# A change to a kernel

A Trainium2 kernel in Tile for eight cores. Each change is traced through the code before it is run; then its result is given, and at the end why.

## The inputs

From the reference program:

~~~python
D_MODEL = 1024
BATCH = 1
SEQ = 1024
DEPTH = 1
BRANCH_WIDTH = D_MODEL // 2
HEAD_DIM = 64
N_BRANCH = 4
CONV_WIDTH_A = BRANCH_WIDTH
CONV_K = 3
NSA_HEADS = BRANCH_WIDTH // HEAD_DIM
NSA_KV_GROUPS = 2
NSA_REP = NSA_HEADS // NSA_KV_GROUPS
NSA_WIDTH = NSA_HEADS * HEAD_DIM
KV_WIDTH = NSA_KV_GROUPS * HEAD_DIM
CMP_BLOCK = 32
CMP_STRIDE = 16
SLC_BLOCK = 64
SLC_TOPN = 16
WIN = 512
Q_BLOCK = 128
NEG = -1e30
FORCE = 1e6
POOL_WINDOWS = (2, 4, 8, 16)
POOL_GROUPS = len(POOL_WINDOWS)
POOL_GROUP_DIM = BRANCH_WIDTH // POOL_GROUPS
POOL_WIDTH = BRANCH_WIDTH
SGU_CHUNK = 128
SGU_GROUPS = 4
SGU_WIDTH = BRANCH_WIDTH
SGU_GROUP_DIM = SGU_WIDTH // SGU_GROUPS
D_FF = 2816
FF_CONV_K = 3
RMS_EPS = 1e-6
IN_SPLITS = (CONV_WIDTH_A, CONV_WIDTH_A, CONV_WIDTH_A, NSA_WIDTH, 6 * KV_WIDTH, 3 * NSA_HEADS,
             POOL_WIDTH, 2 * SGU_WIDTH, N_BRANCH * D_MODEL)
N_IN = sum(IN_SPLITS)
kernel_name = 'hybrid_gated_parallel_mixer'
_drawn_inputs = setup_float32
def setup_float32(seed: int = 0) -> dict:
    key = jax.random.key(0)
    k = jax.random.split(key, 20)
    f32 = jnp.float32
    nrm = lambda kk, shape: jax.random.normal(kk, shape, f32)
    L = DEPTH
    return {
        'x': nrm(k[0], (BATCH, SEQ, D_MODEL)),
        'norm1_g': 1.0 + 0.1 * nrm(k[1], (L, D_MODEL)),
        'w_in': nrm(k[2], (L, D_MODEL, N_IN)) * D_MODEL ** -0.5,
        'conv_a_w': nrm(k[3], (L, CONV_K, CONV_WIDTH_A)) * CONV_K ** -0.5,
        'qk_norm_g': 1.0 + 0.1 * nrm(k[4], (L, 4, HEAD_DIM)),
        'cmp_pe': 0.5 * nrm(k[5], (L, 2, CMP_BLOCK, HEAD_DIM)),
        'cmp_w1': nrm(k[6], (L, 2, CMP_BLOCK * HEAD_DIM, HEAD_DIM)) * (CMP_BLOCK * HEAD_DIM) ** -0.5,
        'cmp_w2': nrm(k[7], (L, 2, HEAD_DIM, HEAD_DIM)) * HEAD_DIM ** -0.5,
        'pool_w': nrm(k[8], (L, POOL_GROUPS, POOL_GROUP_DIM, POOL_GROUP_DIM)) * POOL_GROUP_DIM ** -0.5,
        'pool_scale': 1.0 + 0.1 * nrm(k[9], (L, POOL_WIDTH)),
        'sgu_norm_g': 1.0 + 0.1 * nrm(k[10], (L, SGU_WIDTH)),
        'sgu_w': nrm(k[11], (L, SGU_GROUPS, SGU_CHUNK, SGU_CHUNK)) * SGU_CHUNK ** -0.5,
        'sgu_b': 1.0 + 0.1 * nrm(k[12], (L, SGU_GROUPS, SGU_CHUNK)),
        'w_branch': nrm(k[13], (L, N_BRANCH, BRANCH_WIDTH, D_MODEL)) * BRANCH_WIDTH ** -0.5,
        'w_o': nrm(k[14], (L, D_MODEL, D_MODEL)) * D_MODEL ** -0.5,
        'norm2_g': 1.0 + 0.1 * nrm(k[15], (L, D_MODEL)),
        'w_up': nrm(k[16], (L, D_MODEL, 2 * D_FF)) * D_MODEL ** -0.5,
        'conv_ff_w': nrm(k[17], (L, FF_CONV_K, D_FF)) * FF_CONV_K ** -0.5,
        'w_down': nrm(k[18], (L, D_FF, D_MODEL)) * D_FF ** -0.5,
    }
def setup_float32(seed=0):
    import zlib
    import numpy as np
    out = dict(_drawn_inputs(seed))
    spreads = {}
    factors = {'qk_norm_g': 8.0, 'sgu_norm_g': 2.76}
    for name, (base, spread) in spreads.items():
        noise = np.random.default_rng([zlib.crc32(name.encode()), seed]).standard_normal(out[name].shape)
        drawn = base * np.exp(spread * noise) if base else spread * noise
        out[name] = __import__('jax').numpy.asarray(drawn.astype(out[name].dtype))
    for name, factor in factors.items():
        out[name] = (out[name] * factor).astype(out[name].dtype)
    return out
def setup_inputs():
    return {k: jnp.asarray(v).astype(jnp.bfloat16) for k, v in setup_float32(0).items()}
~~~

## The kernel

This version passes the check below. Parts that the changes do not touch are left out, as marked.

~~~python
import ml_dtypes
import numpy as np
from contextlib import ExitStack
from concourse import bass, mybir
F32 = mybir.dt.float32
BF = mybir.dt.bfloat16
ACT = mybir.ActivationFunctionType
OP = mybir.AluOpType
AX = mybir.AxisListType
GROUPS = [list(range(8))]
NEG = -1e30
def input_shard_spec():
    c = ("core_a", "core_b", "hbm")
    return {"conv_ff_w": (None, None, c), "conv_a_w": (None, None, c)}
def _consts():
    p = np.arange(128)[:, None]
    f = np.arange(128)[None, :]
    ident = (p == f).astype(np.float32)
    mu = np.where(f > p, NEG, 0.0)
    mut = np.where(p > f, NEG, 0.0)
    me = np.where(f <= p, NEG, 0.0)
    met = np.where(p <= f, NEG, 0.0)
# ... lines 23 to 40 left out
def kernel(tc, ins, outs):
    nc = tc.nc
    out = outs[0]
    V, S, PE, PL = nc.vector, nc.scalar, nc.tensor, nc.gpsimd
# ... lines 45 to 47 left out
    d_main = nc.inline_tensor(bf(main_np), name="c_main")
# ... lines 49 to 51 left out
    pid = nc.sync.partition_id()
    x2d = ins["x"][0]
    w_in = ins["w_in"][0]
# ... lines 55 to 58 left out
    def dma(o, i, eng=None, chain=0, after=None):
        ins_ = (eng or nc.sync).dma_start(out=o, in_=i)
        if after is not None:
            tc.add_manual_dep(ins_.ins, after.ins.name, dep, reason="behind the exchange")
        if chain:
            if len(wq) >= chain:
                tc.add_manual_dep(ins_.ins, wq[-chain].ins.name, dep, reason="throttle")
            wq.append(ins_)
        return ins_
    CH = 3
    with ExitStack() as es:
        cst = es.enter_context(tc.sbuf_pool(name="cst", bufs=1))
        wp = es.enter_context(tc.sbuf_pool(name="wp", bufs=14))
        p1 = ExitStack()
        wk = p1.enter_context(tc.sbuf_pool(name="wk", bufs=1))
# ... lines 74 to 76 left out
        def mmt(nm="mm"):
            return pp.tile([128, 512], F32, name=nm, tag="mm", bufs=6)
        def tpt(nm="tp"):
            return pp.tile([128, 1024], BF, name=nm, tag="tp", bufs=1)
        xt = cst.tile([128, 1024], BF, name="xt")
        ident = cst.tile([128, 128], BF, name="ident")
        prg = cst.tile([8, 128], BF, name="prg")
        g1t = cst.tile([128, 8], F32, name="g1t")
        dma(prg[:], ins["norm1_g"][0].rearrange("(k p) -> k p", p=128), eng=nc.scalar)
        dma(ident[:], d_ident[:, :], eng=nc.scalar)
        dma(xt[:], x2d[bass.ds(pid * 128, 128), :])
        prow = cst.tile([64, 128], BF, name="prow")
        prf = cst.tile([128, 64], F32, name="prf")
        V.memset(prow[:], 0.0)
        mhalf = cst.tile([128, 8], F32, name="mhalf")
        PL.memset(mhalf[:], -0.5)
        def whalf(nm):
            return wp.tile([128, 2048], BF, name=nm, tag="W")
        def wcols(nm, c0, n):
            r = []
            for u in range(2):
                v_ = whalf("%s_%d" % (nm, u))[:, 0:4 * n].rearrange("p (k n) -> p k n", k=4)
                dma(v_, w_in[512 * u:512 * u + 512, bass.ds(c0, n) if not isinstance(c0, int) else slice(c0, c0 + n)].rearrange("(k p) n -> p k n", p=128), chain=CH)
                r += [v_[:, k, :] for k in range(4)]
            return r
        w_kva = wcols("w_kva", 2048, 512)
        w_kvb = wcols("w_kvb", 2560, 280)
        w_q = wcols("w_q", 1536, 512)
        for r0, src in ((8, ins["norm2_g"][0].rearrange("(k p) -> k p", p=128)),
                        (16, ins["sgu_norm_g"][0].rearrange("(k p) -> k p", p=128)),
                        (20, ins["pool_scale"][0].rearrange("(k p) -> k p", p=128))):
            dma(prow[r0:r0 + src.shape[0], :], src)
        dma(prow[32:36, 0:64], ins["qk_norm_g"][0])
        for u in range(2):
            dma(prow[36:39, 64 * u:64 * u + 64], ins["conv_a_w"][0])
        aux = cst.tile([128, 28], F32, name="aux")
        dma(aux[:], d_aux[bass.ds(pid * 128, 128), :])
        anyv = aux[:, 0:8]
        R1 = cst.tile([128, 8, 262], BF, name="R1")
        R2 = cst.tile([128, 8, 384], BF, name="R2")
        H = cst.tile([128, 8, 8, 128], BF, name="H")
        TG = cst.tile([128, 8, 4, 128], BF, name="TG")
        ACr = cst.tile([128, 8, 128], BF, name="ACr")
        OB = cst.tile([128, 8, 64], BF, name="OB")
        KC = cst.tile([67, 128], BF, name="KC")
        RX = R1[0:2, :, 0:128]
        ARs = [R2[:, :, 128 * a:128 * a + 128] for a in range(3)]
        cc1 = es.enter_context(tc.collective(
            replica_groups=GROUPS, shared_outs=[R1[:], R2[:], H[:], TG[:], ACr[:], OB[:]], sems=15))
        dma(R2[64:67, :, :], d_krows[:, :].rearrange("a (r f) -> a r f", r=8))
        dma(KC[64:67, :], d_kc[:, :])
        def xchg(cc, i, dst, src, acq, **kw):
            inc = cc.remote_dma_broadcast_einops(dst, src, remote_sem=cc.sems[i], **kw)
            cc.wait_inc(cc.sems[i], inc, acquire=acq)
        A2A = dict(rearrange="R p S f -> S p R f")
        AG = dict(repeat="R p f -> S p R f")
        w1bd = wk.tile([128, 32, 128], BF, name="w1bd", tag="Pm0")
        V.memset(w1bd[0:64, :, 64:128], 0.0)
        PL.memset(w1bd[64:128, :, 0:64], 0.0)
        wac = cst.tile([128, 8, 5, 64], BF, name="wac")
        for i, c0 in enumerate((512, 1024, 0, 2840)):
            dma(wac[:, :, i, :], w_in[:, bass.ds(pid * 64 + c0, 64)].rearrange("(k p) n -> p k n", p=128))
        PL.tensor_copy(wac[:, :, 4, :], wac[:, :, 2, :])
        cmain = cst.tile([128, 5 * 128 + 512 + 1024], BF, name="cmain")
        dma(cmain[:, 0:640], d_main[:, 0:640])
        MU, MUT, ME, MET, TRIL = [cmain[:, i * 128:(i + 1) * 128] for i in range(5)]
        MC = cmain[:, 640:1152].rearrange("p (i n) -> p i n", i=8)
        MCT = cmain[:, 1152:2176]
        pe_n = cst.tile([32, 2, 64], BF, name="pe_n")
        dma(pe_n[:], ins["cmp_pe"][0].rearrange("j l d -> l j d"))
        w2t = cst.tile([128, 128], BF, name="w2t")
        V.memset(w2t[:], 0.0)
        for j in range(2):
            dma(w2t[64 * j:64 * j + 64, 64 * j:64 * j + 64], ins["cmp_w2"][0, j])
        order = [0, 2, 3, 1]
        tp = tpt()
        PE.transpose(tp[:, 0:8], prg[:], ident[0:8, 0:8])
        V.tensor_copy(g1t[:], tp[:, 0:8])
        g1 = g1t[:].unsqueeze(2)
        xT = cst.tile([128, 8, 128], BF, name="xT")
        tp = pp.tile([128, 1024], BF, name="tpx", tag="o", bufs=1)
        for k in range(8):
            PE.transpose(tp[:, k * 128:(k + 1) * 128], xt[:, k * 128:(k + 1) * 128], ident[:])
        for u in range(2):
            V.tensor_tensor(out=xT[:, 4 * u:4 * u + 4, :], in0=tp[:, 512 * u:512 * u + 512].rearrange("p (k s) -> p k s", k=4),
                            in1=g1[:, 4 * u:4 * u + 4].to_broadcast([128, 4, 128]), op=OP.mult)
        st = cst.tile([128, 2], F32, name="st")
        rst = cst.tile([128, 2], F32, name="rst")
        junk = wk.tile([128, 1024], BF, name="junk", tag="t2")
        S.activation(junk[:], xt[:], ACT.Square, accum_out=st[:, 0:1])
        V.tensor_scalar(out=st[:, 1:2], in0=st[:, 0:1], scalar1=1.0 / 1024, scalar2=1e-6, op0=OP.mult, op1=OP.add)
        PL.tensor_tensor(out=rst[:, 0:1], in0=st[:, 1:2], in1=mhalf[:, 0:1], op=OP.pow)
        r0 = rst[:, 0:1]
        epsq = cst.tile([128, 1], F32, name="epsq")
        V.tensor_scalar(out=epsq[:], in0=st[:, 1:2], scalar1=1e-6, scalar2=None, op0=OP.mult)
        V.tensor_scalar(out=rst[:, 1:2], in0=r0, scalar1=-1.0, scalar2=None, op0=OP.mult)
        hn = wk.tile([128, 1024], BF, name="hn", tag="t1")
        V.tensor_scalar(out=hn[:], in0=xt[:], scalar1=r0, scalar2=None, op0=OP.mult)
# ... lines 175 to 177 left out
        hT = cst.tile([128, 8, 128], BF, name="hT")
# ... lines 179 to 181 left out
        cvn = wk.tile([128, 2, 2, 64], BF, name="cvn")
# ... lines 183 to 189 left out
        B1 = wk.tile([128, 8, 262], BF, name="B1", tag="B1")
        B2 = wk.tile([64, 8, 384], BF, name="B2", tag="B2")
# ... lines 192 to 194 left out
        tpc = pp.tile([128, 1024], BF, name="tpc", tag="o", bufs=1)
# ... lines 196 to 199 left out
        sq = wk.tile([128, 12, 64], F32, name="sq")
# ... lines 201 to 204 left out
        ge = wk.tile([128, 24], F32, name="ge")
# ... lines 206 to 210 left out
        V.tensor_scalar(out=ge[:], in0=ge[:], scalar1=1.0, scalar2=None, op0=OP.add)
# ... lines 212 to 217 left out
        rq = cst.tile([128, 12], F32, name="rq")
        tp = tpt("tppr")
        PE.transpose(tp[:, 0:64], prow[:], ident[0:64, 0:64])
        V.tensor_copy(prf[:], tp[:, 0:64])
        V.tensor_scalar(out=prf[0:64, 32:33], in0=prf[0:64, 32:33], scalar1=0.125, scalar2=None, op0=OP.mult)
        def rsq(a, b):
            V.tensor_reduce(out=rq[:, a:b], in_=sq[:, a:b, :], axis=AX.X, op=OP.add)
            V.tensor_scalar(out=rq[:, a:b], in0=rq[:, a:b], scalar1=1.0 / 64, scalar2=epsq[:], op0=OP.mult, op1=OP.add)
            PL.tensor_tensor(out=rq[:, a:b], in0=rq[:, a:b], in1=mhalf[:, 0:b - a], op=OP.pow)
        qn = wk.tile([128, 8, 64], BF, name="qn")
        kn = wk.tile([128, 4, 64], BF, name="kn")
        rsq(8, 12)
        V.tensor_tensor(out=kn[:, 0:2, :], in0=kva[:, 256:384].rearrange("p (g d) -> p g d", g=2),
                        in1=rq[:, 8:10].unsqueeze(2).to_broadcast([128, 2, 64]), op=OP.mult)
        V.tensor_tensor(out=kn[:, 2:4, :], in0=kvb[:, 0:128].rearrange("p (g d) -> p g d", g=2),
                        in1=rq[:, 10:12].unsqueeze(2).to_broadcast([128, 2, 64]), op=OP.mult)
        S.activation(sq[:, 0:8, :], qps[:].rearrange("p (h d) -> p h d", h=8), ACT.Square)
        rsq(0, 8)
# ... lines 236 to 238 left out
        for i in range(4):
            ty, g = i // 2, i % 2
            o_, i_ = B2[:, 4 * g:4 * g + 4, 128 + 128 * ty:256 + 128 * ty], tpk[0:64, i * 128:(i + 1) * 128].unsqueeze(1).to_broadcast([64, 4, 128])
            V.tensor_scalar(out=o_, in0=i_, scalar1=prf[0:64, 34 + ty:35 + ty], scalar2=None, op0=OP.mult)
        V.tensor_tensor(out=qn[:], in0=qps[:].rearrange("p (h d) -> p h d", h=8),
                        in1=rq[:, 0:8].unsqueeze(2).to_broadcast([128, 8, 64]), op=OP.mult)
        tpq = pp.tile([128, 1024], BF, name="tpq", tag="o", bufs=1)
        for h in range(8):
            PE.transpose(tpq[0:64, h * 128:(h + 1) * 128], qn[:, h, :], ident[:])
        S.activation(B2[:, :, 0:128], tpq[0:64, :].rearrange("p (h s) -> p h s", h=8), ACT.Copy, scale=prf[0:64, 32:33])
        xchg(cc1, 1, R2[0:64], B2[:], [R2[0:64]], **A2A)
        w1c = whalf("w1c")[:].rearrange("p (l f) -> p l f", l=32)
        for j in range(2):
            dma(w1c[64 * j:64 * j + 64], ins["cmp_w1"][0, j].rearrange("(l d) f -> d l f", d=64), chain=CH, after=cc1.last_trigger)
        dma(cmain[:, 640:2176], d_main[:, 640:2176], chain=CH)
        poolw = cst.tile([128, 8, 128], BF, name="poolw")
        swn = cst.tile([128, 4, 128], BF, name="swn")
        bB = cst.tile([128, 4, 128], BF, name="bB")
        wsv = wcols("wsv", 3864, 512)
        wsu = wcols("wsu", 3352, 512)
        wm = wcols("wm", pid * 512 + 4376, 512)
        dma(swn[:], ins["sgu_w"][0].rearrange("g t s -> t g s"))
        dma(bB[:].rearrange("p g t -> p (g t)"), ins["sgu_b"][0].rearrange("g t -> (g t)").unsqueeze(0).to_broadcast([128, 512]))
        dma(poolw[64:128], ins["pool_w"][0].rearrange("g (u c) d -> c (g u) d", u=2))
        hid = wk.tile([128, 64], BF, name="hid")
        def cmp_head():
            S.copy(w1bd[0:64, :, 0:64], w1c[0:64])
            V.tensor_copy(w1bd[64:128, :, 64:128], w1c[64:128])
            peT = cst.tile([128, 32], BF, name="peT")
            tpp = tpt("tpp")
            PE.transpose(tpp[:, 0:32], pe_n[:].rearrange("l j d -> l (j d)"), ident[0:32, 0:32])
            V.tensor_copy(peT[:], tpp[:, 0:32])
            yield
            pb = mmt("pb")
            for l in range(32):
                PE.matmul(pb[:, 0:1], w1bd[:, l, :], peT[:, l:l + 1], start=l == 0, stop=l == 31)
            peb = cst.tile([128, 1], F32, name="peb")
            V.tensor_copy(peb[:], pb[:, 0:1])
            yield
            CT = wk.tile([128, 1024], BF, name="CT", tag="pl")
            V.tensor_copy(CT[:].rearrange("p (r s) -> p r s", r=8), R1[:, :, 0:128])
            hc = mmt("hc")
            for l in range(32):
                PE.matmul(hc[:, 0:63], w1bd[:, l, :], CT[:, l:l + 16 * 62 + 1:16], start=l == 0, stop=l == 31)
            ct = wk.tile([128, 64], F32, name="ct")
            ce = wk.tile([128, 64], F32, name="ce")
            V.tensor_scalar(out=ct[:, 0:63], in0=hc[:, 0:63], scalar1=peb[:], scalar2=None, op0=OP.add)
            S.activation(ce[:, 0:63], ct[:, 0:63], ACT.Exp, scale=-1.0)
            V.tensor_scalar(out=ce[:, 0:63], in0=ce[:, 0:63], scalar1=1.0, scalar2=None, op0=OP.add)
            V.reciprocal(ce[:, 0:63], ce[:, 0:63])
            V.tensor_mul(hid[:, 0:63], ct[:, 0:63], ce[:, 0:63])
            yield
        VC = wk.tile([128, 65], BF, name="VC")
        kcs = wk.tile([64, 64], F32, name="kcs")
        rk = cst.tile([64, 2], F32, name="rk")
        kcn = wk.tile([64, 64], BF, name="kcn")
        PL.memset(VC[:], 0.0)
        PL.memset(VC[:, 64:65], 1.0)
        PL.memset(KC[0:64, :], 0.0)
        def cmp_tail():
            kvc = mmt("kvc")
            PE.matmul(kvc[0:63, 0:128], hid[:, 0:63], w2t[:], start=True, stop=True)
            V.tensor_copy(VC[0:63, 0:64], kvc[0:63, 64:128])
            S.activation(kcs[0:63, :], kvc[0:63, 0:64], ACT.Square, accum_out=rk[0:63, 0:1])
            V.tensor_scalar(out=rk[0:63, 1:2], in0=rk[0:63, 0:1], scalar1=1.0 / 64, scalar2=1e-6, op0=OP.mult, op1=OP.add)
            PL.tensor_tensor(out=rk[0:63, 0:1], in0=rk[0:63, 1:2], in1=mhalf[0:63, 0:1], op=OP.pow)
            V.tensor_scalar(out=kcn[0:63, :], in0=kvc[0:63, 0:64], scalar1=rk[0:63, 0:1], scalar2=None, op0=OP.mult)
            yield
            yield
            tpkc = tpt("tpkc")
            PE.transpose(tpkc[0:64, 0:63], kcn[0:63, :], ident[0:63, 0:63])
            V.tensor_scalar(out=KC[0:64, 0:63], in0=tpkc[0:64, 0:63], scalar1=prf[0:64, 33:34], scalar2=None, op0=OP.mult)
            yield
        OS = wk.tile([128, 8, 64], BF, name="OS")
        def qT(i):
            return R2[0:67, i, 0:128]
        def smax_chunk(i, typ, j0, j1, dst):
            ps = mmt("smx")
            n = (j1 - j0) * 128
            masks = []
            if j1 - 1 == i:
                masks.append((MU, (i - j0) * 128))
            if typ == 1 and j0 == i - 4:
                masks.append((ME, 0))
            PE.matmul(ps[:, 0:n], qT(i), R2[0:67, j0:j1, 128 + 128 * typ:256 + 128 * typ],
                      start=True, stop=not masks)
            for a, (m, o) in enumerate(masks):
                PE.matmul(ps[:, o:o + 128], ident[:], m, start=False, stop=a == len(masks) - 1)
            V.tensor_reduce(out=dst, in_=ps[:, 0:n], axis=AX.X, op=OP.max)
        pms = [None, None]
        NMXs = [None, None]
        def att_max(hb):
            pms[hb] = pm = wk2.tile([128, 4, 3, 2], F32, name="pm")
            NMXs[hb] = NMX = wk2.tile([128, 4, 67], BF, name="NMX")
            PL.memset(NMX[:, :, 0:64], 0.0)
            for qi in range(4):
                i = 4 * hb + qi
                for typ in range(2):
                    lo = 0 if typ == 0 else max(0, i - 4)
                    if hb == 0:
                        smax_chunk(i, typ, lo, i + 1, pm[:, qi, typ, 0:1])
                    else:
                        mid = 4 if typ == 0 else lo + 3
                        smax_chunk(i, typ, lo, mid, pm[:, qi, typ, 0:1])
                        smax_chunk(i, typ, mid, i + 1, pm[:, qi, typ, 1:2])
                    yield
        def att_neg(hb):
            pm, NMX = pms[hb], NMXs[hb]
            nch = 1 + hb
            psc = mmt("psc")
            for qi in range(4):
                i = 4 * hb + qi
                PE.matmul(psc[:, qi * 64:(qi + 1) * 64], qT(i), KC[:, 0:64], start=True, stop=False)
                PE.matmul(psc[:, qi * 64:(qi + 1) * 64], ident[:], MC[:, i, :], start=False, stop=True)
            V.tensor_reduce(out=NMX[:, :, 66:67], in_=psc[:, 0:256].rearrange("p (q n) -> p q n", q=4),
                            axis=AX.X, op=OP.max, negate=True)
            V.tensor_reduce(out=NMX[:, :, 64:66], in_=pm[:, :, 0:2, 0:nch], axis=AX.X, op=OP.max, negate=True)
            yield
            pn = mmt("pn")
            for qi in range(4):
                PE.matmul(pn[0:67, qi * 128:(qi + 1) * 128], NMX[:, qi, :], ident[:], start=True, stop=True)
            V.tensor_copy(R2[64:67, 4 * hb:4 * hb + 4, 0:128], pn[64:67, :].rearrange("p (q s) -> p q s", q=4))
            yield
        Pms = [None, None]
        Pcs = [None, None]
        def att_exp(hb):
            Pms[hb] = Pm = wk.tile([128, 2, 4 * hb + 4, 512], BF, name="Pm%d" % hb, tag="Pm%d" % hb)
            Pcs[hb] = Pc = wk2.tile([128, 512], BF, name="Pc")
            for j in range(4 * hb + 4):
                for typ in range(2):
                    i0 = max(j, 4 * hb)
                    i1 = 4 * hb + 4 if typ == 0 else min(4 * hb + 4, j + 5)
                    if i1 <= i0:
                        continue
                    a, b = (i0 - 4 * hb) * 128, (i1 - 4 * hb) * 128
                    ps = mmt("sT")
                    masks = []
                    if i0 == j:
                        masks.append((MUT, a))
                    if typ == 1 and i1 == j + 5:
                        masks.append((MET, b - 128))
                    PE.matmul(ps[:, a:b], R2[0:67, j, 128 + 128 * typ:256 + 128 * typ], R2[0:67, i0:i1, 0:128],
                              start=True, stop=not masks)
                    for c, (m, o) in enumerate(masks):
                        PE.matmul(ps[:, o:o + 128], ident[:], m, start=False, stop=c == len(masks) - 1)
                    S.activation(Pm[:, typ, j, a:b], ps[:, a:b], ACT.Exp)
                    yield
            ps = mmt("sTc")
            PE.matmul(ps[:], KC[:], R2[0:67, 4 * hb:4 * hb + 4, 0:128], start=True, stop=False)
            PE.matmul(ps[:], ident[:], MCT[:, 512 * hb:512 * hb + 512], start=False, stop=True)
            S.activation(Pc[:], ps[:], ACT.Exp)
            yield
        def att_pv(hb):
            Pm, Pc = Pms[hb], Pcs[hb]
            for qp in range(2):
                po = pp.tile([128, 2, 3, 65], F32, name="po", tag="o", bufs=1)
                i0 = 4 * hb + 2 * qp
                for u in range(2):
                    i = i0 + u
                    qs = slice((2 * qp + u) * 128, (2 * qp + u + 1) * 128)
                    for typ in range(2):
                        lo = 0 if typ == 0 else max(0, i - 4)
                        for j in range(lo, i + 1):
                            PE.matmul(po[:, u, 1 + typ, :], Pm[:, typ, j, qs], R1[:, j, 128 + 65 * typ:193 + 65 * typ],
                                      start=j == lo, stop=j == i)
                    PE.matmul(po[:, u, 0, :], Pc[:, qs], VC[:], start=True, stop=True)
                    yield
                cf = wk2.tile([128, 2, 3], F32, name="cf")
                V.reciprocal(cf[:], po[:, :, :, 64])
                V.tensor_mul(cf[:], cf[:], R1[:, i0:i0 + 2, 258:261])
                V.tensor_mul(cf[:, :, 0:1], cf[:, :, 0:1], anyv[:, i0:i0 + 2].unsqueeze(2))
                ow = wk2.tile([128, 2, 3, 64], F32, name="ow")
                V.tensor_tensor(out=ow[:].rearrange("p u b d -> p (u b) d"),
                                in0=po[:].rearrange("p u b d -> p (u b) d")[:, :, 0:64],
                                in1=cf[:].rearrange("p u b -> p (u b)").unsqueeze(2).to_broadcast([128, 6, 64]), op=OP.mult)
                oo = wk2.tile([128, 2, 64], F32, name="oo")
                PL.tensor_add(oo[:], ow[:, :, 0, :], ow[:, :, 1, :])
                PL.tensor_add(OS[:, i0:i0 + 2, :], oo[:], ow[:, :, 2, :])
                yield
        brT = [None] * 4
        def br_d():
            tpw = tpt("tpw")
            for g in range(4):
                PE.transpose(tpw[:, g * 128:(g + 1) * 128], swn[:, g, :], ident[:])
            WT = cst.tile([128, 4, 128], BF, name="WT")
            V.tensor_tensor(out=WT[:], in0=tpw[:, 0:512].rearrange("p (g t) -> p g t", g=4),
                            in1=TRIL.unsqueeze(1).to_broadcast([128, 4, 128]), op=OP.mult)
            psv, psu = mmt("psv"), mmt("psu")
            for k in range(8):
                PE.matmul(psv[:], hM[k], wsv[k], start=k == 0, stop=k == 7)
                if k % 4 == 3:
                    yield
            for c in range(4):
                for k in range(8):
                    PE.matmul(psu[:, c * 128:(c + 1) * 128], wsu[k][:, c * 128:(c + 1) * 128], hM[k], start=k == 0, stop=k == 7)
                yield
            vg = wk.tile([128, 512], F32, name="vg")
            S.activation(vg[:], psv[:], ACT.Gelu)
            uT = wk.tile([128, 4, 128], BF, name="uT")
            S.activation(uT[:].rearrange("p c s -> p (c s)"), psu[:], ACT.Gelu)
            ms = cst.tile([128, 4], F32, name="ms")
            vsq = wk.tile([128, 512], BF, name="vsq")
            S.activation(vsq[:], vg[:], ACT.Square, accum_out=ms[:, 0:1])
            V.tensor_scalar(out=ms[:, 1:2], in0=ms[:, 0:1], scalar1=1.0 / 512, scalar2=1e-6, op0=OP.mult, op1=OP.add)
            PL.tensor_tensor(out=ms[:, 2:3], in0=ms[:, 1:2], in1=mhalf[:, 0:1], op=OP.pow)
            vb = wk.tile([128, 512], BF, name="vb")
            V.tensor_scalar(out=vb[:], in0=vg[:], scalar1=ms[:, 2:3], scalar2=None, op0=OP.mult)
            yield
            yield
            ps = mmt("pmix")
            for g in range(4):
                PE.matmul(ps[:, g * 128:(g + 1) * 128], vb[:, g * 128:(g + 1) * 128], WT[:, g, :], start=True, stop=True)
            mx = wk.tile([128, 4, 128], F32, name="mx")
            for g in range(4):
                V.scalar_tensor_tensor(out=mx[:, g, :], in0=ps[:, g * 128:(g + 1) * 128], scalar=prf[:, 16 + g:17 + g],
                                       in1=bB[:, g, :], op0=OP.mult, op1=OP.add)
            odT = cst.tile([128, 4, 128], BF, name="odT")
            V.tensor_mul(odT[:], mx[:], uT[:])
            brT[3] = odT
            yield
        ACs = wk.tile([128, 8, 128], BF, name="ACs")
        def br_ac():
            ub = wk.tile([128, 514], F32, name="ub")
            pl = wk.tile([128, 528], F32, name="pl", tag="pl")
            V.memset(ub[0:64, 0:2], 0.0)
            V.memset(pl[64:128, 0:16], 0.0)
            abp = []
            for hb in range(2):
                p_ca, p_bp = mmt("pca"), mmt("pbp")
                lo, hi = slice(0, 64), slice(64, 128)
                me_, ot = (lo, hi) if hb == 0 else (hi, lo)
                for k in range(8):
                    PE.matmul(p_ca[:], wac[:, k, 0:2, :], H[:, 4 * hb:4 * hb + 4, k, :], start=k == 0, stop=k == 7)
                    if k % 4 == 3:
                        yield
                ac = wk.tile([128, 512], F32, name="ac")
                S.copy(ac[me_], p_ca[ot])
                V.tensor_tensor(out=ub[me_, 2:514], in0=p_ca[me_], in1=ac[me_], op=OP.mult)
                if hb == 0:
                    S.copy(ub[hi, 0:2], ub[lo, 512:514])
                for k in range(8):
                    PE.matmul(p_bp[:], wac[:, k, 2 + hb:4 + hb, :], H[:, 4 * hb:4 * hb + 4, k, :], start=k == 0, stop=k == 7)
                    if k % 4 == 3:
                        yield
                S.copy(pl[ot, 16:528], p_bp[ot])
                if hb == 0:
                    S.copy(pl[lo, 0:16], pl[hi, 512:528])
                if hb == 0:
                    ab = wk.tile([128, 512], F32, name="ab")
                    S.copy(ab[lo], p_bp[lo])
                else:
                    abp.append(p_bp)
            y = wk.tile([128, 512], F32, name="ya")
            V.tensor_scalar(out=y[:], in0=ub[:, 0:512], scalar1=prf[:, 36:37], scalar2=None, op0=OP.mult)
            V.scalar_tensor_tensor(out=y[:], in0=ub[:, 1:513], scalar=prf[:, 37:38], in1=y[:], op0=OP.mult, op1=OP.add)
            V.scalar_tensor_tensor(out=y[:], in0=ub[:, 2:514], scalar=prf[:, 38:39], in1=y[:], op0=OP.mult, op1=OP.add)
            V.tensor_tensor(out=ACs[0:64, 0:4, :].rearrange("p r s -> p (r s)"), in0=ab[0:64], in1=y[0:64], op=OP.mult)
            V.tensor_tensor(out=ACs[0:64, 4:8, :].rearrange("p r s -> p (r s)"), in0=abp[0][64:128], in1=y[64:128], op=OP.mult)
            t1 = wk.tile([128, 528], F32, name="t1", tag="t1")
            t2 = wk.tile([128, 528], F32, name="t2", tag="t2")
            PL.tensor_add(t1[:, 1:528], pl[:, 1:528], pl[:, 0:527])
            for a_, b_, s_, c_ in ((t2, t1, 2, 8), (t1, t2, 4, 9), (t2, t1, 8, 10)):
                n0 = 2 * s_ - 1
                V.scalar_tensor_tensor(out=a_[:, n0:528], in0=b_[:, n0 - s_:528 - s_], scalar=aux[:, c_:c_ + 1],
                                       in1=b_[:, n0:528], op0=OP.mult, op1=OP.add)
            sc_ = wk.tile([128, 16], F32, name="sc_")
            V.tensor_tensor(out=sc_[64:128], in0=t2[64:128, 16:32], in1=aux[64:128, 12:28], op=OP.mult)
            V.scalar_tensor_tensor(out=ACs[64:128, 0:4, :].rearrange("p r s -> p (r s)"), in0=t2[64:128, 16:528],
                                   scalar=aux[64:128, 11:12], in1=pl[64:128, 16:528], op0=OP.mult, op1=OP.subtract)
            V.tensor_tensor(out=ACs[64:128, 0, 0:16], in0=sc_[64:128], in1=pl[64:128, 16:32], op=OP.subtract)
            V.scalar_tensor_tensor(out=ACs[64:128, 4:8, :].rearrange("p r s -> p (r s)"), in0=t2[0:64, 16:528],
                                   scalar=aux[0:64, 11:12], in1=pl[0:64, 16:528], op0=OP.mult, op1=OP.subtract)
            xchg(cc1, 3, ACr[:], ACs[:], [ACr[:]], **A2A)
            yield
        def gates(i):
            TS = wk.tile([128, 8, 2, 128], BF, name="TS%d" % i, tag="B%d" % (i + 1))
            for b in range(2):
                for hb in range(2):
                    ps = mmt("pg")
                    for k in range(8):
                        PE.matmul(ps[:], wm[k][:, (2 * i + b) * 128:(2 * i + b + 1) * 128], H[:, 4 * hb:4 * hb + 4, k, :], start=k == 0, stop=k == 7)
                        if k % 4 == 3:
                            yield
                    S.activation(TS[:, 4 * hb:4 * hb + 4, b, :], ps[:].rearrange("p (r s) -> p r s", r=4), ACT.Tanh, scale=0.5)
            xchg(cc1, 4 + i, TG[:, :, 2 * i:2 * i + 2, :].rearrange("p r b s -> p r (b s)"), TS[:].rearrange("p r b s -> p r (b s)"), [TG[:]], **A2A)
            yield
        def post_ac():
            oaT = cst.tile([128, 4, 128], BF, name="oaT")
            for u in range(2):
                V.tensor_copy(oaT[64 * u:64 * u + 64], ACr[0:64, u:8:2, :])
            brT[0] = oaT
            ps = mmt("pc")
            for r in range(8):
                PE.matmul(ps[:, (r // 2) * 128:(r // 2 + 1) * 128], poolw[64:128, r, :], ACr[64:128, r, :],
                          start=r % 2 == 0, stop=r % 2 == 1)
            ocT = cst.tile([128, 4, 128], BF, name="ocT")
            V.tensor_tensor(out=ocT[:], in0=ps[:].rearrange("p (g s) -> p g s", g=4),
                            in1=prf[:, 20:24].unsqueeze(2).to_broadcast([128, 4, 128]), op=OP.mult)
            brT[2] = ocT
            yield
        M = cst.tile([128, 8, 128], F32, name="M")
        Mb = cst.tile([128, 8, 128], BF, name="Mb")
        tms = cst.tile([128, 2, 4, 128], F32, name="tms")
        wbs = {}
        def load_wb(br):
            r = []
            for u in range(2):
                v_ = whalf("wb%d%d" % (br, u))[:].rearrange("p (k n) -> p k n", k=2)
                dma(v_, ins["w_branch"][0, br, 256 * u:256 * u + 256, :].rearrange("(k p) n -> p k n", p=128), chain=CH)
                r += [v_[:, 0, :], v_[:, 1, :]]
            wbs[br] = r
        def merge(n_):
            br = order[n_]
            wb = wbs[br]
            for dh in range(2):
                pb_ = mmt("pbr")
                for dt_ in range(4):
                    for k in range(4):
                        c0 = (4 * dh + dt_) * 128
                        PE.matmul(pb_[:, dt_ * 128:(dt_ + 1) * 128], wb[k][:, c0:c0 + 128], brT[br][:, k, :], start=k == 0, stop=k == 3)
                yield
                g_ = TG[:, 2 * br + dh, :, :]
                p4 = pb_[:].rearrange("p (d s) -> p d s", d=4)
                ms_ = M[:, 4 * dh:4 * dh + 4, :]
                if n_ == 0:
                    V.scalar_tensor_tensor(out=ms_, in0=g_, scalar=1.0, in1=p4, op0=OP.add, op1=OP.mult)
                else:
                    tm = tms[:, dh]
                    V.scalar_tensor_tensor(out=tm, in0=g_, scalar=1.0, in1=p4, op0=OP.add, op1=OP.mult)
                    dst = Mb[:, 4 * dh:4 * dh + 4, :] if n_ == 3 else ms_
                    (V if n_ == 3 else PL).tensor_add(dst, ms_, tm)
        for br in order:
            load_wb(br)
        wo = []
        for hf in range(2):
            r = []
            for u in range(2):
                v_ = whalf("wo%d%d" % (hf, u))[:].rearrange("p (k n) -> p k n", k=4)
                dma(v_, ins["w_o"][0, 512 * u:512 * u + 512, 512 * hf:512 * hf + 512].rearrange("(k p) n -> p k n", p=128), chain=CH)
                r += [v_[:, k, :] for k in range(4)]
            wo.append(r)
        def chain_(*gs):
            for g in gs:
                yield from g
        def run(main, fill, every):
            n = 0
            for _ in main:
                n += 1
                if n % every == 0:
                    next(fill, None)
        def mix(a_, b_, na=1, nb=1):
            for n_, _ in enumerate(a_):
                if n_ % na == na - 1:
                    for _i in range(nb):
                        next(b_, None)
        fill = chain_(br_ac(), br_d(), gates(0), gates(1), post_ac(), merge(0), merge(1), merge(2))
        mix(chain_(att_max(0), cmp_head(), att_max(1), cmp_tail()), fill)
        mix(chain_(att_neg(0), att_neg(1)), fill)
        mix(chain_(att_exp(0), att_pv(0), att_exp(1), att_pv(1)), fill, 2)
        xchg(cc1, 6, OB[:], OS[:], [OB[:]], **A2A)
        for _ in fill:
            pass
        obT = cst.tile([128, 4, 128], BF, name="obT")
# ... lines 602 to 608 left out
        wu = wf.tile([128, 8, 2, 352], BF, name="wu")
        for i in range(2):
            dma(wu[:, :, i, :], w_up[:, bass.ds(pid * 352 + 2816 * i, 352)].rearrange("(k p) n -> p k n", p=128), chain=CH)
        FO = H[:].rearrange("p r k s -> p r (k s)").rearrange("p r (h f) -> p r h f", h=2)
        for _ in merge(3):
            pass
        x2 = wf.tile([128, 1024], F32, name="x2")
        x2b = wf.tile([128, 1024], BF, name="x2b")
        jk2 = wf.tile([128, 1024], BF, name="jk2")
        s2 = cst.tile([128, 8], F32, name="s2")
        x2T = wf.tile([128, 8, 128], BF, name="x2T")
        ones2 = cst.tile([2, 128], BF, name="ones2")
        V.memset(ones2[:], 1.0)
        for hf in range(2):
# ... lines 623 to 630 left out
            V.tensor_tensor(out=x2T[:, 4 * hf:4 * hf + 4, :], in0=tp2[:, 0:512].rearrange("p (k s) -> p k s", k=4),
                            in1=prf[:, 8 + 4 * hf:12 + 4 * hf].unsqueeze(2).to_broadcast([128, 4, 128]), op=OP.mult)
            V.scalar_tensor_tensor(out=x2[:, cs], in0=ps[:], scalar=0.5, in1=xt[:, cs], op0=OP.mult, op1=OP.add)
            S.activation(jk2[:, cs], x2[:, cs], ACT.Square, accum_out=s2[:, hf:hf + 1])
            xchg(cc1, 7 + hf, H[:, :, 4 * hf:4 * hf + 4, :].rearrange("p r k s -> p r (k s)"),
                 x2T[:, 4 * hf:4 * hf + 4, :].rearrange("p k s -> p (k s)"), [H[:]], **AG)
        h2_sent = cc1.last_trigger
        V.tensor_add(s2[:, 2:3], s2[:, 0:1], s2[:, 1:2])
        V.tensor_scalar(out=s2[:, 3:4], in0=s2[:, 2:3], scalar1=1.0 / 1024, scalar2=1e-6, op0=OP.mult, op1=OP.add)
        PL.tensor_tensor(out=s2[:, 4:5], in0=s2[:, 3:4], in1=mhalf[:, 0:1], op=OP.pow)
        rhl = cst.tile([128, 2], BF, name="rhl")
        V.tensor_copy(rhl[:, 0:1], s2[:, 4:5])
        V.tensor_sub(rhl[:, 1:2], s2[:, 4:5], rhl[:, 0:1])
        pr = mmt("pr")
        PE.matmul(pr[0:2, 0:128], rhl[:], ident[:], start=True, stop=True)
        rr = cst.tile([2, 128], BF, name="rr")
        V.tensor_copy(rr[:], pr[0:2, 0:128])
        xchg(cc1, 9, RX, rr[:], [RX], **AG)
        ps1.close()
        ps2 = es.enter_context(tc.psum_pool(name="ps2", bufs=1, reuse_waits="tile"))
        MT = ((0, 128), (128, 128), (256, 96))
        cfw = cst.tile([128, 3, 3], BF, name="cfw")
        cff = cst.tile([128, 3, 3], F32, name="cff")
        V.memset(cfw[:], 0.0)
        for a, (m0, mn) in enumerate(MT):
            dma(cfw[0:mn, a, :], ins["conv_ff_w"][0, :, m0:m0 + mn].rearrange("j p -> p j"))
        V.tensor_copy(cff[:], cfw[:])
        wd = []
        wd_r = w_down.rearrange("(r q) n -> q r n", r=8)
        for a, (m0, mn) in enumerate(MT):
            r = []
            for i in range(4):
                v_ = whalf("wd%d%d" % (a, i))[:].rearrange("p (r n) -> p r n", r=2)
                dma(v_[0:mn], wd_r[m0:m0 + mn, 2 * i:2 * i + 2, :], chain=CH, after=h2_sent)
                r += [v_[:, 0, :], v_[:, 1, :]]
            wd.append(r)
        dn = [ps2.tile([128, 512], F32, name="dn%d" % i) for i in range(2)]
        RB = wf.tile([128, 1024], F32, name="RB")
        def fmm(nm):
            return ps2.tile([128, 512], F32, name=nm, tag="fmm", bufs=6)
        banks = {}
        def up_mm(a, hb, kh):
            m0, mn = MT[a]
            if kh == 0:
                banks[a, hb] = (fmm("fg"), fmm("fu"))
            for u in range(2):
                for k in range(4):
                    PE.matmul(banks[a, hb][u][0:mn, :], wu[:, 4 * kh + k, u, m0:m0 + mn], H[:, 4 * hb:4 * hb + 4, 4 * kh + k, :],
                              start=kh == 0 and k == 0, stop=kh == 1 and k == 3)
        gss, ATs = {}, {}
        def up_tail(a, hb):
            m0, mn = MT[a]
            pg, pu = banks[a, hb]
            if hb == 0:
                gss[a] = wf.tile([128, 1026], F32, name="gs", bufs=2)
                ATs[a] = wf.tile([128, 8, 128], BF, name="AT", bufs=2)
# ... lines 687 to 690 left out
            y = wf.tile([128, 512], F32, name="fy", bufs=2)
# ... lines 692 to 694 left out
            sy = wf.tile([128, 512], F32, name="fsy", bufs=2)
# ... lines 696 to 700 left out
        def down(a, hf):
            mn = MT[a][1]
            for r in range(8):
                PE.matmul(dn[hf][:], ARs[a][0:mn, r, :], wd[a][r][0:mn, hf * 512:(hf + 1) * 512],
                          start=a == 0 and r == 0, stop=a == 2 and r == 7)
# ... lines 706 to 715 left out
        for hb in range(2):
# ... lines 717 to 721 left out
        for hb in range(2):
# ... lines 723 to 727 left out
        for hf in range(2):
            down(2, hf)
            fin = wf.tile([128, 512], BF, name="fin%d" % hf)
# ... lines 731 to 734 left out
~~~

## The check

Each version is built for the chip and then run in the instruction-level simulator with its race detector on. The run must end, and the outputs must be finite and agree with the reference within bounds. A version can fail by a data race, a semaphore race, a deadlock, NaN or inf, wrong values, a read of memory that it has not written, or a refusal by the build. The simulator fills memory that was never written with NaN and refuses most reads of bytes that still belong to an earlier tile. Tile gives a tile its slot at its first write; tiles of one tag take their slots in the order in which the code first writes them, while other ready work may be reordered; a deadlock over slots is found when the kernel is built.

## Change 1, to the kernel above

~~~diff
--- before.py
+++ after.py
@@ -92,16 +92,16 @@
         PL.memset(mhalf[:], -0.5)
         def whalf(nm):
             return wp.tile([128, 2048], BF, name=nm, tag="W")
-        def wcols(nm, c0, n):
+        def wcols(nm, c0, n, ch=CH, after=None):
             r = []
             for u in range(2):
                 v_ = whalf("%s_%d" % (nm, u))[:, 0:4 * n].rearrange("p (k n) -> p k n", k=4)
-                dma(v_, w_in[512 * u:512 * u + 512, bass.ds(c0, n) if not isinstance(c0, int) else slice(c0, c0 + n)].rearrange("(k p) n -> p k n", p=128), chain=CH)
+                dma(v_, w_in[512 * u:512 * u + 512, bass.ds(c0, n) if not isinstance(c0, int) else slice(c0, c0 + n)].rearrange("(k p) n -> p k n", p=128), chain=ch, after=after)
                 r += [v_[:, k, :] for k in range(4)]
             return r
-        w_kva = wcols("w_kva", 2048, 512)
-        w_kvb = wcols("w_kvb", 2560, 280)
-        w_q = wcols("w_q", 1536, 512)
+        w_kva = wcols("w_kva", 2048, 512, 0)
+        w_kvb = wcols("w_kvb", 2560, 280, 0)
+        w_q = wcols("w_q", 1536, 512, 0)
         for r0, src in ((8, ins["norm2_g"][0].rearrange("(k p) -> k p", p=128)),
                         (16, ins["sgu_norm_g"][0].rearrange("(k p) -> k p", p=128)),
                         (20, ins["pool_scale"][0].rearrange("(k p) -> k p", p=128))):
@@ -118,11 +118,13 @@
         TG = cst.tile([128, 8, 4, 128], BF, name="TG")
         ACr = cst.tile([128, 8, 128], BF, name="ACr")
         OB = cst.tile([128, 8, 64], BF, name="OB")
-        KC = cst.tile([67, 128], BF, name="KC")
+        KC = cst.tile([128, 128], BF, name="KC")
         RX = R1[0:2, :, 0:128]
         ARs = [R2[:, :, 128 * a:128 * a + 128] for a in range(3)]
         cc1 = es.enter_context(tc.collective(
             replica_groups=GROUPS, shared_outs=[R1[:], R2[:], H[:], TG[:], ACr[:], OB[:]], sems=15))
+        V.memset(R2[64:128, :, :], 0.0)
+        V.memset(KC[:], 0.0)
         dma(R2[64:67, :, :], d_krows[:, :].rearrange("a (r f) -> a r f", r=8))
         dma(KC[64:67, :], d_kc[:, :])
         def xchg(cc, i, dst, src, acq, **kw):
@@ -136,7 +138,6 @@
         wac = cst.tile([128, 8, 5, 64], BF, name="wac")
         for i, c0 in enumerate((512, 1024, 0, 2840)):
             dma(wac[:, :, i, :], w_in[:, bass.ds(pid * 64 + c0, 64)].rearrange("(k p) n -> p k n", p=128))
-        PL.tensor_copy(wac[:, :, 4, :], wac[:, :, 2, :])
         cmain = cst.tile([128, 5 * 128 + 512 + 1024], BF, name="cmain")
         dma(cmain[:, 0:640], d_main[:, 0:640])
         MU, MUT, ME, MET, TRIL = [cmain[:, i * 128:(i + 1) * 128] for i in range(5)]
@@ -247,19 +248,20 @@
             PE.transpose(tpq[0:64, h * 128:(h + 1) * 128], qn[:, h, :], ident[:])
         S.activation(B2[:, :, 0:128], tpq[0:64, :].rearrange("p (h s) -> p h s", h=8), ACT.Copy, scale=prf[0:64, 32:33])
         xchg(cc1, 1, R2[0:64], B2[:], [R2[0:64]], **A2A)
+        a2a2 = cc1.last_trigger
         w1c = whalf("w1c")[:].rearrange("p (l f) -> p l f", l=32)
         for j in range(2):
-            dma(w1c[64 * j:64 * j + 64], ins["cmp_w1"][0, j].rearrange("(l d) f -> d l f", d=64), chain=CH, after=cc1.last_trigger)
-        dma(cmain[:, 640:2176], d_main[:, 640:2176], chain=CH)
+            dma(w1c[64 * j:64 * j + 64], ins["cmp_w1"][0, j].rearrange("(l d) f -> d l f", d=64), chain=CH, after=a2a2)
+        dma(cmain[:, 640:2176], d_main[:, 640:2176], chain=CH, after=a2a2)
         poolw = cst.tile([128, 8, 128], BF, name="poolw")
         swn = cst.tile([128, 4, 128], BF, name="swn")
         bB = cst.tile([128, 4, 128], BF, name="bB")
-        wsv = wcols("wsv", 3864, 512)
-        wsu = wcols("wsu", 3352, 512)
-        wm = wcols("wm", pid * 512 + 4376, 512)
-        dma(swn[:], ins["sgu_w"][0].rearrange("g t s -> t g s"))
-        dma(bB[:].rearrange("p g t -> p (g t)"), ins["sgu_b"][0].rearrange("g t -> (g t)").unsqueeze(0).to_broadcast([128, 512]))
-        dma(poolw[64:128], ins["pool_w"][0].rearrange("g (u c) d -> c (g u) d", u=2))
+        wsv = wcols("wsv", 3864, 512, after=a2a2)
+        wsu = wcols("wsu", 3352, 512, after=a2a2)
+        wm = wcols("wm", pid * 512 + 4376, 512, after=a2a2)
+        dma(swn[:], ins["sgu_w"][0].rearrange("g t s -> t g s"), after=a2a2)
+        dma(bB[:].rearrange("p g t -> p (g t)"), ins["sgu_b"][0].rearrange("g t -> (g t)").unsqueeze(0).to_broadcast([128, 512]), after=a2a2)
+        dma(poolw[64:128], ins["pool_w"][0].rearrange("g (u c) d -> c (g u) d", u=2), after=a2a2)
         hid = wk.tile([128, 64], BF, name="hid")
         def cmp_head():
             S.copy(w1bd[0:64, :, 0:64], w1c[0:64])
@@ -275,7 +277,7 @@
             peb = cst.tile([128, 1], F32, name="peb")
             V.tensor_copy(peb[:], pb[:, 0:1])
             yield
-            CT = wk.tile([128, 1024], BF, name="CT", tag="pl")
+            CT = wk.tile([128, 1024], BF, name="CT", tag="B1")
             V.tensor_copy(CT[:].rearrange("p (r s) -> p r s", r=8), R1[:, :, 0:128])
             hc = mmt("hc")
             for l in range(32):
@@ -294,7 +296,6 @@
         kcn = wk.tile([64, 64], BF, name="kcn")
         PL.memset(VC[:], 0.0)
         PL.memset(VC[:, 64:65], 1.0)
-        PL.memset(KC[0:64, :], 0.0)
         def cmp_tail():
             kvc = mmt("kvc")
             PE.matmul(kvc[0:63, 0:128], hid[:, 0:63], w2t[:], start=True, stop=True)
@@ -311,7 +312,7 @@
             yield
         OS = wk.tile([128, 8, 64], BF, name="OS")
         def qT(i):
-            return R2[0:67, i, 0:128]
+            return R2[:, i, 0:128]
         def smax_chunk(i, typ, j0, j1, dst):
             ps = mmt("smx")
             n = (j1 - j0) * 128
@@ -320,7 +321,7 @@
                 masks.append((MU, (i - j0) * 128))
             if typ == 1 and j0 == i - 4:
                 masks.append((ME, 0))
-            PE.matmul(ps[:, 0:n], qT(i), R2[0:67, j0:j1, 128 + 128 * typ:256 + 128 * typ],
+            PE.matmul(ps[:, 0:n], qT(i), R2[:, j0:j1, 128 + 128 * typ:256 + 128 * typ],
                       start=True, stop=not masks)
             for a, (m, o) in enumerate(masks):
                 PE.matmul(ps[:, o:o + 128], ident[:], m, start=False, stop=a == len(masks) - 1)
@@ -377,14 +378,14 @@
                         masks.append((MUT, a))
                     if typ == 1 and i1 == j + 5:
                         masks.append((MET, b - 128))
-                    PE.matmul(ps[:, a:b], R2[0:67, j, 128 + 128 * typ:256 + 128 * typ], R2[0:67, i0:i1, 0:128],
+                    PE.matmul(ps[:, a:b], R2[:, j, 128 + 128 * typ:256 + 128 * typ], R2[:, i0:i1, 0:128],
                               start=True, stop=not masks)
                     for c, (m, o) in enumerate(masks):
                         PE.matmul(ps[:, o:o + 128], ident[:], m, start=False, stop=c == len(masks) - 1)
                     S.activation(Pm[:, typ, j, a:b], ps[:, a:b], ACT.Exp)
                     yield
             ps = mmt("sTc")
-            PE.matmul(ps[:], KC[:], R2[0:67, 4 * hb:4 * hb + 4, 0:128], start=True, stop=False)
+            PE.matmul(ps[:], KC[:], R2[:, 4 * hb:4 * hb + 4, 0:128], start=True, stop=False)
             PE.matmul(ps[:], ident[:], MCT[:, 512 * hb:512 * hb + 512], start=False, stop=True)
             S.activation(Pc[:], ps[:], ACT.Exp)
             yield
@@ -458,6 +459,7 @@
             yield
         ACs = wk.tile([128, 8, 128], BF, name="ACs")
         def br_ac():
+            S.copy(wac[:, :, 4, :], wac[:, :, 2, :])
             ub = wk.tile([128, 514], F32, name="ub")
             pl = wk.tile([128, 528], F32, name="pl", tag="pl")
             V.memset(ub[0:64, 0:2], 0.0)
@@ -489,7 +491,7 @@
                 else:
                     abp.append(p_bp)
             y = wk.tile([128, 512], F32, name="ya")
-            V.tensor_scalar(out=y[:], in0=ub[:, 0:512], scalar1=prf[:, 36:37], scalar2=None, op0=OP.mult)
+            S.activation(y[:], ub[:, 0:512], ACT.Copy, scale=prf[:, 36:37])
             V.scalar_tensor_tensor(out=y[:], in0=ub[:, 1:513], scalar=prf[:, 37:38], in1=y[:], op0=OP.mult, op1=OP.add)
             V.scalar_tensor_tensor(out=y[:], in0=ub[:, 2:514], scalar=prf[:, 38:39], in1=y[:], op0=OP.mult, op1=OP.add)
             V.tensor_tensor(out=ACs[0:64, 0:4, :].rearrange("p r s -> p (r s)"), in0=ab[0:64], in1=y[0:64], op=OP.mult)
@@ -592,7 +594,7 @@
                     for _i in range(nb):
                         next(b_, None)
         fill = chain_(br_ac(), br_d(), gates(0), gates(1), post_ac(), merge(0), merge(1), merge(2))
-        mix(chain_(att_max(0), cmp_head(), att_max(1), cmp_tail()), fill)
+        mix(chain_(cmp_head(), att_max(0), att_max(1), cmp_tail()), fill)
         mix(chain_(att_neg(0), att_neg(1)), fill)
         mix(chain_(att_exp(0), att_pv(0), att_exp(1), att_pv(1)), fill, 2)
         xchg(cc1, 6, OB[:], OS[:], [OB[:]], **A2A)
@@ -653,7 +655,7 @@
         cff = cst.tile([128, 3, 3], F32, name="cff")
         V.memset(cfw[:], 0.0)
         for a, (m0, mn) in enumerate(MT):
-            dma(cfw[0:mn, a, :], ins["conv_ff_w"][0, :, m0:m0 + mn].rearrange("j p -> p j"))
+            dma(cfw[0:mn, a, :], ins["conv_ff_w"][0, :, m0:m0 + mn].rearrange("j p -> p j"), after=h2_sent)
         V.tensor_copy(cff[:], cfw[:])
         wd = []
         wd_r = w_down.rearrange("(r q) n -> q r n", r=8)
~~~

### Trace

1. Hunks in order.
 - `wcols` gains `ch` and `after`; w_kva, w_kvb and w_q use `ch=0` (tag W, list `wq`).
 - KC grows from 67 to 128 partitions; V memsets cover R2[64:128] and KC.
 - The GpSimd copy into wac column 4 goes away.
 - `a2a2` is captured after exchange 1; cmain's second half, wsv, wsu, wm, swn, bB and poolw get `after=a2a2`.
 - CT moves from tag "pl" to "B1".
 - `PL.memset(KC[0:64, :], 0.0)` goes.
 - Attention matmuls take R2[:, ...] instead of R2[0:67, ...].
 - `S.copy` for wac column 4 enters br_ac; the first conv tap becomes a ScalarE activation.
 - cmp_head runs before att_max(0).
 - cfw loads get `after=h2_sent`.

2. `wcols` and the throttle. With chain=0, `if chain:` is false, so the six loads are neither throttled nor appended. The list then starts at the first w1c load: lengths 0, 1, 2 put no throttle edge on w1c's two loads and cmain's; wsv's first load sees length 3 and takes `wq[-3]`, the first w1c load. The index is valid. Tag W has 14 slots: 6 for the first weights, w1c 7th, wsv/wsu/wm to 13, wb01 through wb00 starting at 14; the 15th waits for w_kva's readers, which depend on no later load.

3. Can `after=a2a2` close a cycle? Exchange 1 sends B2. B2 is built from qn and kn, from w_q, w_kva, w_kvb, ident and prow's loads, none of which carries `after`. Late-loaded tiles are read in cmp_head (w1c), att_neg and att_exp (MC, MCT), br_d (swn, bB, wsv, wsu), gates (wm) and post_ac (poolw), all behind exchange 1 in the code. The masks in cmain[:, 0:640] load without an edge. Lines 175-199 are left out, but the late tiles swn, bB, poolw, wsv, wsu and wm are only named after exchange 1. No backward edge appears.

4. Contraction over 128 rows. Could rows 67 to 127 hold NaN? `V.memset(R2[64:128, :, :], 0.0)` covers all 8 x 384 columns, then the DMA overwrites 64:67. Exchange 1 writes R2[0:64] only; att_neg writes R2[64:67, 4hb:4hb+4, 0:128]. Rows 67:128 stay zero on both operands. For `PE.matmul(..., qT(i), KC[:, 0:64])` both have 128 partitions, and KC's rows 67:128 are zero by `V.memset(KC[:], 0.0)`. The added products are 0 x 0. The operands stay bf16 and start at partition 0.

5. The KC replacement. Rows 0:64, columns 63:128 are to stay zero, as before: the new memset gives that. The memset precedes `dma(KC[64:67, :], d_kc[:, :])` in code and overlaps it, so Tile orders the pair; likewise R2's. The later write KC[0:64, 0:63] by V follows the memset. Were the order lost, the krows would be wiped, but tracked WAW dependencies hold it.

6. R2 is a shared output: may a peer write rows 64:128 while this core still memsets or reads them? Peers' writes into those rows are the feed-forward exchanges, on partly hidden lines, which target ARs. A peer's AT needs H from exchanges 7 and 8, whose x2T needs OB, received from every core's exchange 6. This core's OS is complete only after its attention matmuls, which wait for the memset. Exchange 1 touches partitions 0:64, disjoint from the memset. The chain orders the wider read as well as the old one.

7. wac column 4. Its only printed readers are the hb=1 matmuls, `wac[:, k, 2 + hb:4 + hb, :]` = columns 3:5. The copy now stands first in br_ac, before those matmuls and after the load of column 2. hb=0 reads columns 2:4 and 0:2 only. ScalarE SBUF to SBUF is legal, and its neighbour on ScalarE, the w1bd copy, waits for w1c only, which step 3 showed free of cycles.

8. CT in tag "B1", one slot. Code order of first writes: B1 tile, CT, TS0. cmp_head's third segment writes CT after two `next(fill)` calls; br_ac alone yields 4 + 4 + 1 = 9 times, br_d follows, so TS0 is far later. Sizes: B1 8 x 262 x 2 = 4192 bytes, CT 2048, TS0 4096; the tag's maximum is unchanged, and "pl" keeps pl's 2112.

9. Does CT overwrite B1 while exchange 0 still sends it? B1 is presumably exchange 0's source, on left-out lines. CT's first write needs B1's slot, so it waits for B1's release, which depends on all its accessors; the send is one of them. TS0 in the same tag and AT's three sends over two buffers need the same release. Also CT reads R1, available only after exchange 0's arrival, and the send does not need CT. Neither a cycle nor a plain overlap follows.

10. Had CT stayed in "pl", cmp_head first would be fatal: pl's memset comes on fill trip 1, CT on main trip 3, while pl lives to fill trip 9. The tag change removes this. Remaining lifetimes in the new order: pb and hc are written and read within one segment; tpp in the one-buffer "tp" is copied out before its yield, tpw likewise. "mm" has six slots; on main trip 3 the live tiles are hc and br_ac's p_ca (p_bp later), about two or three. In hb=1 p_ca and p_bp plus one smx make three. During br_d, psv and psu plus one main tile make three. No slot deadlock.

11. Trip counts: 3 + 8 + 8 + 3 = 22 main yields, as before, so the fill stands at the same place at att_neg. hid is written in cmp_head and read in cmp_tail. w1bd shares "Pm0" (8192 bytes each); Pm0 is first written in att_exp(0), after cmp_head. Running cmp_head ahead of att_max needs w1c, R1 and peT's pe_n only, each written earlier.

12. `S.activation(y[:], ub[:, 0:512], ACT.Copy, scale=prf[:, 36:37])`: the Trainium skill's ScalarE page gives func(scale * in + bias) with a [128,1] scale, so it equals the former product. prf column 36 is loaded for both partition halves. ub columns 0:2 come from the memset and the copy, the rest from the two products. The y accumulation on V follows by dependency.

13. cfw: `h2_sent` is assigned before `ps1.close()`, so the name exists. The memset of cfw precedes the loads, and `V.tensor_copy(cff[:], cfw[:])` follows them; exchange 8's trigger needs neither. No wait runs backward.

14. Weighing: no fault was traced. The riskiest new access is CT's write into B1's slot; B1's release after its send closes it. Next is the 128-row contraction, closed by the two V memsets. Residual doubt lies in left-out lines around exchanges 0 and 2. The forecast is a pass.

Verdict before the run: it passes the check (chance of passing: 88 in 100).

### Result

The version passed the check.

## Why change 1 passed

A near version deadlocked:

~~~text
concourse.bass_interp.DeadlockException: Deadlock detected!
Tile CT_418 (needed by I-419, InstTensorCopy from kernel.py::281) is waiting for a slot of tag 'pl' of pool 'wk' (bufs=1); all of that tag's slots are held by pl_370.
Tile wo00_354 (needed by I-355, InstDMACopy from kernel.py::60) is waiting for a slot of tag 'W' of pool 'wp' (bufs=14); all of that tag's slots are held by wb00_338, wb01_340, wb10_350, wb11_352, wb20_342, wb21_344, wb30_346, wb31_348, wm_0_319, wm_1_321, wsu_0_315, wsu_1_317, wsv_0_311, wsv_1_313.
If the tiles on a line above must be live at the same time, raise bufs= for their tag or give some of them another tag.
[cut]
~~~

From that version to this one:

~~~diff
--- before.py
+++ after.py
@@ -278,5 +278,5 @@
             V.tensor_copy(peb[:], pb[:, 0:1])
             yield
-            CT = wk.tile([128, 1024], BF, name="CT", tag="pl")
+            CT = wk.tile([128, 1024], BF, name="CT", tag="B1")
             V.tensor_copy(CT[:].rearrange("p (r s) -> p r s", r=8), R1[:, :, 0:128])
             hc = mmt("hc")
~~~

The easiest place to break was the slot of `CT`. The change puts `cmp_head()` first, so `CT` is first written after two fill trips. Trip 1 has already run `V.memset(pl[64:128, 0:16], 0.0)`, and `pl` is needed until the ninth yield of `br_ac`. In the earlier kernel `att_max(0)` came first: ten fill trips preceded `CT`, so `pl` was finished.

The near version keeps `tag="pl"`. Its message says `CT_418` waits for the one slot, held by `pl_370`. The cycle likely closes through tag "mm": `hc` reads `CT`, and the `p_bp` banks, from which `pl` is finished, are first written after `hc`. The `wo00_354` line, with all 14 W slots held, likely follows from that stall.

The rule, from the check's text and the message: a tag's slot goes to tiles in the order of their first writes, and passes on only when its holder is released. With `tag="B1"`, `CT` follows the tile `B1`, likely the source of exchange 0 (lines left out), which needs nothing written after `CT`. `TS0` comes much later. The slot does not grow: 4192 bytes against 2048 and 4096.

On a chip. No chip run of this version is shown, and a pass in the simulator leaves that open.

The trace in hindsight. Step 10 decided it: "Had CT stayed in "pl", cmp_head first would be fatal", with trips 1, 3 and 9 counted correctly, and the near run shows that deadlock.

Step 2 is false at "wb01 through wb00 starting at 14": `order = [0, 2, 3, 1]` loads `wb00` first, so it is 14th and `wb01` 15th. Step 11 is false at "needs w1c, R1 and peT's pe_n only": `cmp_head` also reads `ident` and the zeroed halves of `w1bd`, both written earlier.

Steps 6 and 9 rested on left-out lines, step 9 with "presumably"; the pass settles their doubts for the simulator only.

To carry over. When interleaved generators are reordered, recount for each single-slot tag which tile is first written first, and whether its last use needs anything issued after the next tile of that tag.
